# A change to a kernel

A Trainium2 kernel in Tile. Each change is traced through the code before it is run; then its result is given, and at the end why.

## The inputs

From the reference program:

~~~python
D_MODEL = 1024
BATCH = 1
SEQ = 512
DEPTH = 1
MEM_LEN = 256
HEAD_DIM = 64
N_MIXERS = 4
MIX_W = 256
Q_BLOCK = 128
NSA_HEADS = 4
NSA_KV_HEADS = 2
NSA_GROUP = NSA_HEADS // NSA_KV_HEADS
CMP_LEN = 32
CMP_STRIDE = 16
CMP_HID = 256
SEL_BLOCK = 64
SEL_TOPK = 8
WINDOW = 512
FORCE_SCORE = 1e4
SB_HEADS = 4
RNN_W = 256
RNN_BLOCKS = 4
RNN_BW = RNN_W // RNN_BLOCKS
CONV_W = 4
LRU_C = 8.0
MLA_HEADS = 4
MLA_Q_RANK = 192
MLA_KV_RANK = 128
MLA_NOPE = 64
MLA_ROPE = 32
MLA_V = 64
ROPE_THETA = 10000.0
X_HEADS = 4
X_HEAD_DIM = 128
N_GROUPS = 4
EXPERTS_PER_GROUP = 8
N_EXPERTS = N_GROUPS * EXPERTS_PER_GROUP
TOPK_IN_GROUP = 2
D_EXPERT = 512
EXPERT_CHUNK = 256
DN_ALPHA = (2.0 * DEPTH) ** 0.25
DN_BETA = (8.0 * DEPTH) ** -0.25
LN_EPS = 1e-5
RMS_EPS = 1e-6
IN_OFFSETS = tuple(int(o) for o in np.concatenate([[0], np.cumsum(IN_SPLITS)[:-1]]))
N_IN = sum(IN_SPLITS)
kernel_name = 'hybrid_nsa_sb_rglru_mla_hmoe_deepnorm'
~~~

The reference program's inputs, by name, type and shape:

~~~text
x: float32 [1, 512, 1024]
mem: float32 [1, 256, 1024]
w_in: float32 [1, 1024, 6764]
nsa_cmp_pos: float32 [1, 2, 32, 64]
nsa_cmp_w1: float32 [1, 2, 2048, 256]
nsa_cmp_w2: float32 [1, 2, 256, 64]
rnn_conv_w: float32 [1, 4, 256]
rnn_conv_b: float32 [1, 256]
rnn_ga_w: float32 [1, 4, 64, 64]
rnn_ga_b: float32 [1, 256]
rnn_gx_w: float32 [1, 4, 64, 64]
rnn_gx_b: float32 [1, 256]
rnn_lambda: float32 [1, 256]
mla_q_norm: float32 [1, 192]
mla_kv_norm: float32 [1, 128]
mla_w_uq: float32 [1, 192, 384]
mla_w_ukv: float32 [1, 128, 512]
w_branch: float32 [1, 4, 256, 1024]
w_out: float32 [1, 1024, 1024]
ln1_g: float32 [1, 1024]
ln1_b: float32 [1, 1024]
x_wq: float32 [1, 1024, 512]
x_wkv: float32 [1, 1024, 1024]
x_wo: float32 [1, 512, 1024]
ln2_g: float32 [1, 1024]
ln2_b: float32 [1, 1024]
moe_rg_w: float32 [1, 1024, 4]
moe_rg_b: float32 [1, 4]
moe_re_w: float32 [1, 1024, 32]
moe_re_b: float32 [1, 32]
moe_w_gu: float32 [1, 32, 1024, 1024]
moe_w_down: float32 [1, 32, 512, 1024]
ln3_g: float32 [1, 1024]
ln3_b: float32 [1, 1024]
~~~

## The kernel

This version passes the check below. Parts that the changes do not touch are left out, as marked.

~~~python
from contextlib import ExitStack
import numpy as np
import concourse.bass as bass
import concourse.bacc as bacc
import concourse.tile as tile
from concourse import mybir
from concourse.bass_utils import run_bass_kernel_spmd
F32 = mybir.dt.float32
F32R = mybir.dt.float32r
BF16 = mybir.dt.bfloat16
I32 = mybir.dt.int32
U32 = mybir.dt.uint32
AF = mybir.ActivationFunctionType
ALU = mybir.AluOpType
AX = mybir.AxisListType
PSUM = bass.MemoryType.PSUM
S = 512
D = 1024
NT = 4
NK = 8
E = 32
ALPHA = 2.0 ** 0.25
NEG = -1.0e30
SLOT = 64
SHARED = ((0, 0), (0, 1))
RW = 40
RING = 9, 3, 8, 4, 3, 4
IN_BUFS = 23
S_BUFS = 8
SW = 520
BR_BUFS = 4
_W = (256, 128, 128, 128, 128, 128, 128, 12, 256, 256, 256, 256, 256, 192, 128, 32, 4096)
_O = np.concatenate([[0], np.cumsum(_W)[:-1]]).astype(int)
(O_AQ, O_AKC, O_AVC, O_AKS, O_AVS, O_AKW, O_AVW, O_AG, O_BQ, O_BK, O_BV, O_CX, O_CG, O_DCQ, O_DCKV,
 O_DKR, O_MG) = [int(o) for o in _O]
N_IN = int(sum(_W))
T_KC, T_VC, T_Q0, T_Q1, T_KS, T_KW, T_MIX, T_BQ0, T_BQ1, T_BK0, T_BK1, T_CKV, T_CQ, T_X0, T_X1, T_G0, T_G1 = range(17)
def _r(a, n):
    return np.arange(a, a + n)
_TILES = [
# ... lines 41 to 46 left out
_C_IDENT = 0
_C_ALIBI = 128
_C_CAUSAL = _C_ALIBI + 512
_C_SB1 = _C_CAUSAL + 512
_C_SB0 = _C_SB1 + 128
_C_END = _C_SB0 + 128
_C_CMP = _C_END
_C_ROPE = _C_CMP + 512
_C_PERM = _C_ROPE + 512
_C_ALL = _C_PERM + 128
_M_IOTA = 0
_M_IDX = 0
_M_GRP = 256
_M_END = _M_GRP + 32
_M_TRI = _M_END
_M_ALL = _M_TRI + 128
_P_CONVW = 0
_P_CONVB = 8
_P_GAB = 10
_P_GXB = 12
_P_LAM = 14
_P_QN = 16
_P_KVN = 18
_P_POS = 19
_P_W2 = 51
_P_END = _P_W2 + 256
# ... lines 73 to 104 left out
def _ktiles(w, n):
    k, c = w.shape
    return np.ascontiguousarray(w.reshape(k // 128, 128, c // n, n).transpose(2, 1, 0, 3))
# ... lines 108 to 138 left out
    dn = g["moe_w_down"][0].reshape(E, 2, 2, 128, 2, 512)
# ... lines 140 to 168 left out
def f32(ap):
    return ap.bitcast(F32)
class K:
    def __init__(self, tc, a, dbg=None):
        self.tc, self.nc, self.a, self.dbg = tc, tc.nc, a, dbg or {}
        self.n = 0
    def t(self, pool, shape, dt=F32, tag=None, bufs=None):
        self.n += 1
        kw = {} if bufs is None else {"bufs": bufs}
        return pool.tile(shape, dt, tag=tag, name=f"{tag}_{self.n}", **kw)
    def pool(self, st, name, bufs=1, **kw):
        return st.enter_context(self.tc.tile_pool(name=name, bufs=bufs, **kw))
    def dump(self, name, ap):
        if name in self.dbg:
            self.nc.sync.dma_start(self.dbg[name], ap)
    def raw(self, src, wp=None):
        t = self.t(wp or self.wp, [128, 1024], F32, "raw", 3)
        self.nc.sync.dma_start(t, src)
        return t
    def split(self, h, l, src):
        self.nc.scalar.activation(h, src, AF.Copy)
        self.nc.vector.tensor_tensor(l, src, f32(h), op=ALU.subtract)
    def wsplit(self, src, pool=False, r=None, wp=None):
        r = self.raw(src, wp) if r is None else r
        h = self.t(wp or self.wp, [128, 1024], F32R, "wh", 2 if wp is None else 3)
        l = self.t(wp or self.wp, [128, 1024], F32R, "wl", 2 if wp is None else 3)
        self.nc.scalar.activation(h, r, AF.Copy)
        (self.nc.gpsimd if pool else self.nc.vector).tensor_tensor(l, r, f32(h), op=ALU.subtract)
        return h, l
    def recip(self, t):
        for i in range(0, t.shape[1], 128):
            self.nc.vector.reciprocal(t[:, i:i + 128], t[:, i:i + 128])
    def mm(self, out, lhsT, rhs, start, stop):
        self.nc.tensor.matmul(out, lhsT, rhs, start=start, stop=stop, skip_group_check=True)
    def mm3(self, out, pairs, start=True, stop=True):
        n = len(pairs)
        for s in range(3):
            for i, (lh, ll, rh, rl) in enumerate(pairs):
                self.mm(out, ll if s == 2 else lh, rl if s == 1 else rh, start and s == 0 and i == 0,
                        stop and s == 2 and i == n - 1)
    def build(self):
        with ExitStack() as st:
            self.base = self.pool(st, "base")
            self.ident = self.t(self.base, [128, 128], F32, "ident")
            with ExitStack() as sw:
                self.wp = self.pool(sw, "wp")
                self.front()
                self.right = self.pool(st, "right", side="right")
                self.mid(st)
            self.moe(st)
# ... lines 219 to 269 left out
    def cc(self, o, n):
        return self.cst[:, o - 128:o - 128 + n]
    def pp(self, o, n=1):
        return self.prm[:, o:o + n]
# ... lines 274 to 278 left out
        def weight(i, half):
            r, h, l = [z[:, 512 * half:512 * half + 512] for z in w[i]]
            nc.sync.dma_start(r, a["winf"][(T_KC, T_VC)[i]][:, 512 * half:512 * half + 512])
            nc.scalar.activation(h, r, AF.Copy)
            (nc.gpsimd if i else nc.vector).tensor_tensor(l, r, f32(h), op=ALU.subtract)
        def column(k):
            r = self.t(self.ip, [128, 512], F32, "in", IN_BUFS)
            nc.sync.dma_start(r, a["xT"][k])
            self.split(self.XH[:, k, :], self.XL[:, k, :], r)
# ... lines 288 to 298 left out
    def first_proj(self, w):
        ps = [self.t(self.ps, [128, 512], F32, "mm", 3) for _ in range(2)]
        for i in range(2):
            for k in range(NK):
                _, h, l = [z[:, 128 * k:128 * k + 128] for z in w[i]]
                for s, (x, y) in enumerate(((h, self.XH), (h, self.XL), (l, self.XH))):
                    self.mm(ps[i], x, y[:, k, :], k == 0 and s == 0, k == NK - 1 and s == 2)
        return ps
    def proj(self, t, r=None):
        h, l = self.wsplit(self.a["winf"][t], r=r)
        ps = self.t(self.ps, [128, 512], F32, "mm", 3)
        self.mm3(ps, [(h[:, 128 * k:128 * k + 128], l[:, 128 * k:128 * k + 128], self.XH[:, k, :], self.XL[:, k, :])
                      for k in range(NK)])
        return ps
    def copy_out(self, ps, tag=None, bufs=None):
        t = self.t(self.ip, [128, 512], F32, tag, bufs) if tag else self.t(self.fp, [128, SW], F32, "S", S_BUFS)[:, :512]
        self.nc.scalar.activation(t, ps, AF.Copy)
        return t
    def stack_q(self, ps, scales=(1.0, 1.0)):
        nc = self.nc
        out = []
        for i in range(2):
            own, oth = slice(64 * i, 64 * i + 64), slice(64 - 64 * i, 128 - 64 * i)
            s = self.t(self.ip, [128, 512], F32R, "in", IN_BUFS)
            nc.scalar.activation(s[own], ps[own], AF.Copy, scale=scales[i])
            nc.vector.scalar_tensor_tensor(s[oth], ps[own], scales[i], f32(s[own]), op0=ALU.mult, op1=ALU.subtract)
            out.append(s)
        return out
# ... lines 327 to 339 left out
    def nsa_gates(self):
        nc = self.nc
        p = self.t(self.ps, [128, 512], F32, "t", 2)
        for q in range(NT):
            nc.tensor.transpose(p[:, 128 * q:128 * q + 128], self.tmix[:, 128 * q:128 * q + 128], self.ident)
        g = self.t(self.cp, [128, 4, 12], F32, "g12")
        nc.scalar.activation(g, p.rearrange("p (q c) -> p q c", c=128)[:, :, 96:108], AF.Tanh, scale=0.5)
        nc.vector.tensor_scalar(g, g, 0.5, 0.5, op0=ALU.mult, op1=ALU.add)
        self.g12 = g
    def values(self):
        acc = [self.t(self.ps, [128, 512], F32, "mm", 3) for _ in range(3)] + [self.t(self.ps, [128, 512], F32, "o", 1)]
# ... lines 351 to 361 left out
    def gelu2(self, x, n):
        nc = self.nc
        s = self.stile()[:, :n]
        nc.scalar.activation(s, x, AF.Square)
        nc.vector.tensor_scalar(s, s, 0.044715, 1.0, op0=ALU.mult, op1=ALU.add)
        nc.vector.tensor_tensor(s, s, x, op=ALU.mult)
        nc.scalar.activation(s, s, AF.Tanh, scale=float(np.sqrt(2.0 / np.pi)))
        nc.vector.scalar_tensor_tensor(s, s, 1.0, x, op0=ALU.add, op1=ALU.mult)
        return s
    def stile(self):
        return self.t(self.fp, [128, SW], F32, "S", S_BUFS)
# ... lines 373 to 375 left out
        for i, src in enumerate(srcs):
# ... lines 377 to 396 left out
    def compress_hidden(self, c):
        ph = self.chid
        r = [[], []]
        for j in range(2):
            for i in range(2):
                t = self.t(self.ip, [128, 512], F32, "in", IN_BUFS)
                self.nc.sync.dma_start(t, self.a["w1"][2 * c + i][:, 512 * j:512 * j + 512])
                r[i].append(t)
        for j in range(4):
            for i in range(2):
                self.mm(ph[64 * i:64 * i + 64, 0:256], self.cw[i][c // 2][:, 4 * (c % 2) + j].rearrange("p g c -> p (g c)"),
                        r[i][j // 2][:, 256 * (j % 2):256 * (j % 2) + 256], c == 0 and j == 0, c == 3 and j == 3)
# ... lines 409 to 415 left out
        pt = self.t(self.ps, [128, 512], F32, "t", 2)
        for k in range(2):
            nc.tensor.transpose(pt[:, 128 * k:128 * k + 128], hid[:, 128 * k:128 * k + 128], self.ident)
        hT = self.stile()[:, :256].rearrange("p (k c) -> p k c", c=128)
# ... lines 420 to 461 left out
        pt = self.t(self.ps, [128, 512], F32, "t", 2)
# ... lines 463 to 466 left out
    def transposed(self, ptiles):
# ... lines 468 to 483 left out
        return sorted(out, key=lambda z: z[0])
    def softmax(self, score, bias, scale, gate=None):
        nc, fp = self.nc, self.fp
        sm = self.t(fp, [128, 2, 4], F32, "sm", 4)
        tiles = []
# ... lines 489 to 505 left out
    def score64(self, qs, kh, kl):
        def f(q):
            n = max(256, 128 * (q + 1))
            ps = self.t(self.ps, [128, 512], F32, "s", 2)
            for i, k in enumerate((kh, kl)):
                self.mm(ps[:, :n], qs[:, 128 * q:128 * q + 128], k[:, :n], i == 0, i == 1)
            return ps
        return f
    def pv(self, o, half, pts, vcol, start, stop):
        for kt, p in pts:
            self.mm(o[64 * half:64 * half + 64, 128 * kt:512], self.v[kt][:, vcol:vcol + 64], p,
                    start and kt == 0, stop and kt == NT - 1)
    def branch(self, o):
        h = self.t(self.fp, [128, 512], F32R, "brh", BR_BUFS)
        l = self.t(self.fp, [128, 512], F32R, "brl", BR_BUFS)
        self.split(h, l, o)
        return h, l
# ... lines 523 to 536 left out
    def sb_proj(self):
        qs = self.stack_q(self.proj(T_BQ0)) + self.stack_q(self.proj(T_BQ1))
        ks = self.stack_k(self.proj(T_BK0)) + self.stack_k(self.proj(T_BK1))
        return qs, ks
# ... lines 541 to 571 left out
        nc, fp, ip, ps = self.nc, self.fp, self.ip, self.ps
# ... lines 573 to 658 left out
                def score(q, qh=qh, ql=ql, kh=khs[h], kl=kls[h]):
                    n = max(256, 128 * (q + 1))
                    sp = self.t(ps, [128, 512], F32, "s", 2)
                    tk = slice(128 * q, 128 * q + 128)
                    self.mm3(sp[:, :n], [(qh[0:96, tk], ql[0:96, tk], kh[0:96, :n], kl[0:96, :n])])
                    return sp
# ... lines 665 to 774 left out
    def mixed(self, mix):
        nc = self.nc
        self.XH = self.t(self.base, [128, 8, 512], F32R, "XH")
        self.XL = self.t(self.base, [128, 8, 512], F32R, "XL")
        for d in range(8):
            nc.scalar.activation(self.XH[:, d, :], mix[d], AF.Copy, scale=0.5)
            nc.vector.scalar_tensor_tensor(self.XL[:, d, :], mix[d], 0.5, f32(self.XH[:, d, :]), op0=ALU.mult, op1=ALU.subtract)
    def load_ln(self, pool, name, tag=None, bufs=None):
        src = self.a[name]
        out = []
        for i in range(2):
            t = self.t(pool, [128, 1024], F32, tag[i] if tag else f"ln{i}", bufs)
            self.nc.gpsimd.dma_start(t, bass.AP(tensor=src.tensor, offset=src.offset + 1024 * i, ap=[[0, 128], [1, 1024]]))
            out.append(t)
        return out
    def residual(self, stat, q, ch, p, scale):
        z = self.xt[q][:, 512 * ch:512 * ch + 512]
        self.nc.vector.scalar_tensor_tensor(z, z, scale, p, op0=ALU.mult, op1=ALU.add, accum_out=stat[:, ch:ch + 1])
    def norm_whole(self, z, stat, scr):
        nc = self.nc
        c = lambda i: stat[:, i:i + 1]
        nc.vector.tensor_scalar(c(2), c(0), c(1), -1.0 / D, op0=ALU.add, op1=ALU.mult)
        nc.scalar.activation(scr, z, AF.Square, bias=c(2), accum_out=c(3))
        nc.vector.tensor_scalar(c(4), c(3), 1.0 / D, 1e-5, op0=ALU.mult, op1=ALU.add)
        nc.gpsimd.tensor_tensor(c(5), c(4), self.mhalf, op=ALU.pow)
    def norm_square(self, stat, q, ch, scr):
        c = lambda i: stat[:, i:i + 1]
        if ch == 0:
            self.nc.vector.tensor_scalar(c(6), c(0), -2.0 / D, None, op0=ALU.mult)
        cs = slice(512 * ch, 512 * ch + 512)
        self.nc.scalar.activation(scr, self.xt[q][:, cs], AF.Square, bias=c(6), accum_out=c(3 + ch))
    def norm_stats(self, stat, n=1):
        nc = self.nc
        c = lambda i: stat[:, i * n:i * n + n]
        nc.vector.tensor_tensor(c(2), c(0), c(1), op=ALU.add)
        nc.vector.tensor_scalar(c(2), c(2), -1.0 / D, None, op0=ALU.mult)
        nc.vector.tensor_tensor(c(7), c(2), c(6), op=ALU.subtract)
        nc.vector.tensor_tensor(c(7), c(7), c(7), op=ALU.mult)
        nc.vector.tensor_scalar(c(7), c(7), -1.0, 1e-5, op0=ALU.mult, op1=ALU.add)
        nc.vector.tensor_tensor(c(3), c(3), c(4), op=ALU.add)
        nc.vector.scalar_tensor_tensor(c(3), c(3), 1.0 / D, c(7), op0=ALU.mult, op1=ALU.add)
        nc.vector.tensor_copy(c(7), c(2))
        nc.gpsimd.tensor_tensor(c(5), c(3), self.mhalf.to_broadcast([128, n]), op=ALU.pow)
        nc.gpsimd.tensor_tensor(c(6), c(2), c(5), op=ALU.mult)
    def norm_apply(self, z, stat, gb):
        nc = self.nc
        c = lambda i: stat[:, i:i + 1]
        for h in range(2):
            cs = slice(512 * h, 512 * h + 512)
            nc.vector.scalar_tensor_tensor(z[:, cs], z[:, cs], c(2), gb[0][:, cs], op0=ALU.add, op1=ALU.mult)
            nc.vector.scalar_tensor_tensor(z[:, cs], z[:, cs], c(5), gb[1][:, cs], op0=ALU.mult, op1=ALU.add)
    def restore(self, mp, ps):
        nc = self.nc
        self.xt = [self.t(self.right, [128, 1024], F32, f"xt{q}", 1) for q in range(NT)]
        for ch in range(2):
            gb = []
            for i in range(2):
                p = self.t(ps, [128, 512], F32, "acc", 4)
                for k in range(4):
                    r = NK * i + 4 * ch + k
                    self.mm(p[:, 128 * k:128 * k + 128], self.gbt[:, r:r + 1].to_broadcast([128, 128]), self.ident, True, True)
                gb.append(p)
            cs = slice(512 * ch, 512 * ch + 512)
            for q in range(NT):
                z = self.xt[q][:, cs]
                nc.gpsimd.tensor_tensor(z, f32(self.XH[:, q, cs]), f32(self.XL[:, q, cs]), op=ALU.add)
                nc.vector.tensor_tensor(z, z, gb[0], op=ALU.mult)
                nc.vector.tensor_tensor(z, z, gb[1], op=ALU.add)
    def mid(self, outer):
        nc, a = self.nc, self.a
        self.xt = []
        for q in range(NT):
            t = self.t(self.right, [128, 1024], F32, f"xt{q}")
            nc.gpsimd.dma_start(t, a["x"][128 * q:128 * q + 128])
            self.xt.append(t)
        self.mhalf = self.t(self.right, [128, 1], F32, "mhalf1")
        nc.gpsimd.memset(self.mhalf, -0.5)
        self.mc = self.t(self.right, [128, _M_END], F32, "mc")
        nc.gpsimd.dma_start(self.mc, a["mcst"][:, :_M_END])
        self.ops = self.pool(outer, "ops", space=PSUM)
        with ExitStack() as st:
# ... lines 856 to 861 left out
            ml = self.t(mw, [128, 8, 256], F32R, "ml")
            gb = self.load_ln(mg, "ln1")
            stat = [self.t(mq, [128, 8], F32, "stat", 8) for _ in range(NT)]
            XH, XL = self.XH, self.XL
            with ExitStack() as sw:
                pre = self.pool(sw, "pre", side="right")
                for ch in range(2):
# ... lines 869 to 901 left out
            TH = self.t(self.base, [128, 8, 512], F32R, "XH")
            TL = self.t(self.base, [128, 8, 512], F32R, "XL")
# ... lines 904 to 919 left out
            def project(f):
                h, l = self.wsplit(a["wq"][f])
                p = self.t(ps, [128, 512], F32, "acc", 4)
                self.mm3(p, [(h[:, 128 * k:128 * k + 128], l[:, 128 * k:128 * k + 128], TH[:, k, :], TL[:, k, :])
                             for k in range(NK)])
                qh = self.t(mp, [128, 512], F32R, "qh", 3)
                ql = self.t(mp, [128, 512], F32R, "ql", 3)
                self.split(qh, ql, p)
                qs.append((qh, ql))
# ... lines 929 to 994 left out
            for q in range(NT):
                tk = slice(128 * q, 128 * q + 128)
                zT = self.t(self.wp, [128, 1024], F32, "raw", 3).rearrange("p (k c) -> p k c", c=128)
                for ch in range(2):
                    cs = slice(512 * ch, 512 * ch + 512)
                    p = self.t(ps, [128, 512], F32, "acc", 4)
                    self.mm3(p, [(oh[:, k, tk], ol[:, k, tk], wo[k][0][:, cs], wo[k][1][:, cs]) for k in range(4)])
                    with self.tc.high_priority():
                        self.residual(stat[q], q, ch, p, ALPHA)
                        self.norm_square(stat[q], q, ch, self.t(mq, [128, 1024], BF16, "sq")[:, :512])
                        p = self.t(ps, [128, 512], F32, "t", 2)
                        for k in range(4):
                            kk = 4 * ch + k
                            nc.tensor.transpose(p[:, 128 * k:128 * k + 128], self.xt[q][:, 128 * kk:128 * kk + 128], self.ident)
                        nc.scalar.activation(zT[:, 4 * ch:4 * ch + 4, :], p.rearrange("p (k c) -> p k c", c=128), AF.Copy)
                with self.tc.high_priority():
                    self.norm_stats(stat[q])
                    pl = self.t(ps, [128, 512], F32, "s" if q < NT - 1 else "t", 2)
                    for k in range(NK):
                        self.mm(pl[:RW, :128], rw[:, k, :], zT[:, k, :], k == 0, k == NK - 1)
                    lt = self.t(mq, [128, 128], F32, "lt", 2)
                    nc.vector.tensor_copy(lt[:RW], pl[:RW, :128])
                    nc.tensor.transpose(pl[:, 128:128 + RW], lt[:RW], self.ident[:RW, :RW])
                    self.route(mq, q, pl[:, 128:128 + RW], pl[:, 256:256 + E], rb, stat[q])
                z = self.xt[q]
                nc.scalar.activation(z, z, AF.Identity, scale=stat[q][:, 5:6], bias=stat[q][:, 6:7])
                nc.scalar.activation(self.XH[:, q, :], z, AF.Copy)
                for ch in range(2):
                    cs = slice(512 * ch, 512 * ch + 512)
                    (nc.vector if q == NT - 1 and ch else nc.gpsimd).tensor_tensor(self.XL[:, q, cs], z[:, cs], f32(self.XH[:, q, cs]), op=ALU.subtract)
    def route_init(self, mq, tri):
        rp = self.right
        self.tri = self.t(rp, [128, 256], BF16, "tri")
        self.nc.gpsimd.dma_start(tri, self.a["mcst"][:, _M_TRI:_M_ALL])
        self.nc.vector.tensor_copy(self.tri[:, 0:128], tri)
        self.nc.vector.memset(self.tri[:, 128:256], 1.0)
        self.ones = tri
        self.nc.vector.memset(tri, 1.0)
        self.asg = [self.t(rp, [128, E], BF16, f"asg{q}") for q in range(NT)]
        self.cum = [self.t(rp, [128, E], BF16, f"cum{q}") for q in range(NT)]
        self.rk = [self.t(rp, [128, 2], F32, f"rk{q}") for q in range(NT)]
        self.sids = self.t(rp, [128, 2 * NT], F32, "sids")
        self.sid = [self.sids[:, 2 * q:2 * q + 2] for q in range(NT)]
        self.w = self.t(rp, [128, 4, 2], F32, "w")
        self.lg4 = self.t(rp, [128, 4, RW], F32, "lg4")
        self.mx4 = self.t(rp, [128, 4, 2, 8], F32, "mx4")
        self.eidx = [self.t(rp, [128, 2], F32, f"eidx{q}") for q in range(NT)]
        self.cnt = self.t(rp, [128, 1], I32, "cnti")
    def router_weights(self, mid, mp, ps, rw, rb, gbt):
        nc = self.nc
        bw = self.t(mid, [128, 512], F32, "PT", 4)[:, :8 * RW].rearrange("p (k c) -> p k c", c=RW)
        sw = self.t(mp, [128, 2, RW], F32, "sw")
        nc.vector.tensor_tensor(bw, rw, gbt[:, 8:16].unsqueeze(2).to_broadcast([128, 8, RW]), op=ALU.mult)
        nc.vector.tensor_tensor(rw, rw, gbt[:, 0:8].unsqueeze(2).to_broadcast([128, 8, RW]), op=ALU.mult)
        for i, w in enumerate((rw, bw)):
            nc.vector.tensor_reduce(sw[:, i], w.rearrange("p k c -> p c k"), axis=AX.X, op=ALU.add)
        p = self.t(ps, [128, 512], F32, "s", 2)
        self.mm(p[:, :2 * RW], self.ones, sw.rearrange("p a c -> p (a c)"), True, True)
        nc.vector.tensor_copy(rb[:, 0], p[:, 0:RW])
        nc.vector.tensor_tensor(rb[:, 1], rb[:, 1], p[:, RW:2 * RW], op=ALU.add)
    def route(self, mp, q, logits, pr, rb, stat):
        nc = self.nc
        io = self.mc[:, _M_IOTA:_M_IOTA + E]
# ... lines 1058 to 1079 left out
        rk, sid = self.rk[q], self.sid[q]
# ... lines 1081 to 1083 left out
        nc.vector.scalar_tensor_tensor(sid, ei, float(SLOT), rk, op0=ALU.mult, op1=ALU.add)
# ... lines 1085 to 1090 left out
    def route_weights(self, mp, ps):
        nc = self.nc
        gl, mx, w = self.lg4[:, :, 0:4], self.mx4, self.w
        sc = self.t(mp, [128, 3, 4], F32, "wsc")
        c = lambda i: sc[:, i].unsqueeze(2)
        p = self.t(ps, [128, 512], F32, "s", 2)
        self.mm(p[:, 0:E], self.tri[:, 128:256], self.cum[NT - 1], True, True)
        nc.vector.tensor_reduce(sc[:, 0, 0:1], p[:, 0:E], axis=AX.X, op=ALU.max)
        nc.vector.tensor_copy(self.cnt, sc[:, 0, 0:1])
        nc.vector.tensor_tensor(gl, gl, mx[:, :, 0, 0:1].to_broadcast([128, 4, 4]), op=ALU.subtract)
        nc.scalar.activation(gl, gl, AF.Exp)
        nc.vector.tensor_tensor(c(0), mx[:, :, 1, 1:2], mx[:, :, 1, 0:1], op=ALU.subtract)
        nc.scalar.activation(c(0), c(0), AF.Exp)
        nc.vector.tensor_reduce(sc[:, 1], gl, axis=AX.X, op=ALU.add)
        nc.vector.scalar_tensor_tensor(c(2), c(0), 1.0, c(1), op0=ALU.add, op1=ALU.mult)
        nc.vector.reciprocal(w[:, :, 0:1], c(2))
        nc.vector.tensor_tensor(w[:, :, 1:2], w[:, :, 0:1], c(0), op=ALU.mult)
    def onehots(self, rel, n):
        nc = self.nc
        oh = [self.t(self.m0, [128, 256], F32R, f"oh{q}")[:, :n] for q in range(NT)]
        io = self.mc[:, _M_IOTA:_M_IOTA + n]
        for q in range(NT):
            t = self.t(self.m0, [128, 256], F32, "wt", 3)[:, :n]
            nc.vector.tensor_scalar(t, io, rel[q][:, 0:1], None, op0=ALU.is_equal)
            nc.vector.scalar_tensor_tensor(oh[q], io, rel[q][:, 1:2], t, op0=ALU.is_equal, op1=ALU.add)
        return oh
    def weigh(self, rel, n):
        nc = self.nc
        io = self.mc[:, _M_IOTA:_M_IOTA + n]
        wo = [self.t(self.m0, [128, 256], F32, f"oh{q}")[:, :n] for q in range(NT)]
        for q in range(NT):
            t = [self.t(self.m0, [128, 256], F32, "wt", 3)[:, :n] for _ in range(2)]
            for j in range(2):
                nc.vector.tensor_scalar(t[j], io, rel[q][:, j:j + 1], self.w[:, q, j:j + 1], op0=ALU.is_equal, op1=ALU.mult)
            nc.vector.tensor_tensor(wo[q], t[0], t[1], op=ALU.add)
        return wo
    def gather(self, ps, oh, n, dst, first=False):
        blocks = [self.t(ps, [128, 2, 256], F32, "acc", 4) for _ in range(4)] if first else None
        order = [(q, b) for q in range(NT) for b in range(4)] if first else [(q, b) for b in range(4) for q in range(NT)]
        p = None
        for q, b in order:
            if first:
                p = blocks[b]
            elif q == 0:
                p = self.t(ps, [128, 2, 256], F32, "s", 2)
            for i in range(2):
                d = 2 * b + i
                for j, xs in enumerate((self.XH, self.XL)):
                    self.mm(p[:, i, :n], xs[:, q, 128 * d:128 * d + 128], oh[q], q == 0 and i == 0 and j == 0, q == NT - 1 and j == 1)
            if q == NT - 1:
                for k, t in enumerate(dst):
                    w = t.shape[2]
                    for d in (2 * b, 2 * b + 1):
                        self.nc.scalar.activation(t[:, d, :], p[:, d - 2 * b, w * k:w * k + w], AF.Identity,
                                                  scale=self.gbt[:, d:d + 1], bias=self.gbt[:, NK + d:NK + d + 1])
    def slots(self, mp, ps, wo, cols):
        nc = self.nc
        n = cols.stop - cols.start
        pt = self.t(ps, [128, 512], F32, "s", 2)
        for q in range(NT):
            nc.tensor.transpose(pt[:n, 128 * q:128 * q + 128], wo[q][:, cols], self.ident)
        ohT = self.t(mp, [128, 512], F32R, "ohT", 2)
        ws = self.t(mp, [128, 1], F32, "ws", 3)
        nc.scalar.activation(ohT[:n], pt[:n], AF.Copy, accum_out=ws[:n])
        nc.vector.tensor_scalar(ohT[:n], pt[:n], 0.0, None, op0=ALU.not_equal)
        return ohT, ws
    def combine(self, ps, rows, ohT, yh, yl, last=None, scale=1.0):
        n = 0
        for ch in range(2):
            cs = slice(512 * ch, 512 * ch + 512)
            for q in range(NT):
                p = self.t(ps, [128, 512], F32, "acc", 4) if last is not None and n % 3 else self.t(ps, [128, 512], F32, "s", 2)
                n += 1
                self.mm(p, ohT[:rows, 128 * q:128 * q + 128], yh[:rows, cs], True, False)
                self.mm(p, ohT[:rows, 128 * q:128 * q + 128], yl[:rows, cs], False, True)
                z = self.xt[q][:, cs]
                if last is None:
                    self.nc.vector.scalar_tensor_tensor(z, z, scale, p, op0=ALU.mult, op1=ALU.add)
                else:
                    self.residual(last[0][q], q, ch, p, 1.0)
                    last[1](q, ch)
    def halves(self, mp):
        t = self.t(mp, [128, 1024], F32, "hh", 1)
        return t[:, :512], t[:, 512:]
    def chunk(self, src):
        self.cn += 1
        if self.cn - 1 in self.once:
            pool, tag = self.once[self.cn - 1]
            t = self.t(pool, [128, 1024], F32, tag, 1)
            self.nc.sync.dma_start(t, src)
            return t
        i = self.ci % sum(RING)
        self.ci += 1
        for pool, n in zip(self.rings, RING):
            if i < n:
                break
            i -= n
        t = self.t(pool, [128, 1024], F32, "ring", n)
        self.nc.sync.dma_start(t, src)
        return t
    def load_pair(self, p):
        a = self.a
        gu = [[], []]
        dn = [[], []]
        for k in range(NK):
            for i in range(2):
                gu[i].append(self.chunk(a["gu"][2 * p + i, k]))
        for k in range(4):
            for i in range(2):
                dn[i].append(self.chunk(a["dn"][2 * p + i, k]))
        return gu, dn
    def hidden(self, ps, xg, gu, tag):
        pg = [self.t(ps, [128, 512], F32, tag, 4 if tag == "acc" else 2) for _ in range(2)]
        for k in range(NK):
            for ch in range(2):
                for i in (1, 0):
                    self.mm(pg[ch][64 * i:64 * i + 64], xg[:, k, 64 * i:64 * i + 64],
                            gu[i][k][:, 512 * ch:512 * ch + 512], k == 0, k == NK - 1)
        return pg
    def down(self, mp, ps, pg, ws, dn, last=False):
        nc = self.nc
        h, hT = self.halves(mp)
        with self.tc.high_priority():
            nc.scalar.activation(h, pg[0], AF.Silu)
            nc.vector.tensor_tensor(h, h, pg[1], op=ALU.mult)
            pt = self.t(ps, [128, 512], F32, "s", 2)
            for k in range(4):
                nc.tensor.transpose(pt[:, 128 * k:128 * k + 128], h[:, 128 * k:128 * k + 128], self.ident)
            nc.scalar.activation(hT, pt, AF.Copy)
        py = [self.t(ps, [128, 512], F32, "t", 2) for _ in range(2)]
        for ch in range(2):
            for k in range(4):
                for i in (1, 0):
                    self.mm(py[ch][64 * i:64 * i + 64], hT[:, 128 * k + 64 * i:128 * k + 64 * i + 64],
                            dn[i][2 * ch + k // 2][:, 512 * (k % 2):512 * (k % 2) + 512], k == 0, k == 3)
        yh = self.t(self.m2, [128, 1024], F32R, "yh", 1)
        yl = self.t(self.m2, [128, 1024], F32R, "yl", 1)
        for ch in range(2):
            cs = slice(512 * ch, 512 * ch + 512)
            if last:
                nc.vector.tensor_scalar(yh[:, cs], py[ch], ws, None, op0=ALU.mult)
            else:
                nc.scalar.activation(yh[:, cs], py[ch], AF.Copy, scale=ws)
            nc.vector.scalar_tensor_tensor(yl[:, cs], py[ch], ws, f32(yh[:, cs]), op0=ALU.mult, op1=ALU.subtract)
        return yh, yl
    def overflow(self, m1, mp, ps):
        nc, tc, a = self.nc, self.tc, self.a
        most = nc.values_load(self.cnt[0:1, 0:1], min_val=0, max_val=S)
        with tc.If(most > SLOT):
            off = self.t(mp, [128, 1], F32, "off")
            eid = self.t(mp, [128, 1], F32, "eid")
            nc.vector.memset(off, 0.0)
            with tc.For_i(SLOT, most, SLOT):
                nc.vector.tensor_scalar(off, off, float(SLOT), None, op0=ALU.add)
                nc.vector.memset(eid, 0.0)
                with tc.For_i(0, E, 1) as e:
                    self.overflow_expert(m1, mp, ps, off, eid, a["gu"][bass.ds(e, 1)], a["dn"][bass.ds(e, 1)])
                    nc.vector.tensor_scalar(eid, eid, 1.0, None, op0=ALU.add)
    def overflow_expert(self, m1, mp, ps, off, eid, gu, dn):
# ... lines 1250 to 1256 left out
        xg = self.t(mp, [128, 8, 128], F32, "xg", 2)[:, :, :SLOT]
        self.gather(ps, oh, SLOT, [xg])
        wo = self.weigh(rel, SLOT)
        ohT, ws = self.slots(m1, ps, wo, slice(0, SLOT))
        def stream(src, n, parts):
            for c in range(n):
                w = self.t(self.m2, [128, 1024], F32, ("yh", "yl")[c % 2], 1)
                nc.sync.dma_start(w, src[0, c])
                for i in range(2):
                    out, lhs, start, stop = parts(c, i)
                    self.mm(out[:SLOT], lhs, w[:, 512 * i:512 * i + 512], start, stop)
        pg = [self.t(ps, [128, 512], F32, "acc", 4) for _ in range(2)]
        stream(gu, NK, lambda c, i: (pg[i], xg[:, c, :], c == 0, c == NK - 1))
        h, hT = self.halves(mp)
        nc.scalar.activation(h[:SLOT], pg[0][:SLOT], AF.Silu)
        nc.vector.tensor_tensor(h[:SLOT], h[:SLOT], pg[1][:SLOT], op=ALU.mult)
        pt = self.t(ps, [128, 512], F32, "s", 2)
        for k in range(4):
            nc.tensor.transpose(pt[:, SLOT * k:SLOT * k + SLOT], h[:SLOT, 128 * k:128 * k + 128], self.ident[:SLOT, :SLOT])
        nc.scalar.activation(hT[:, :4 * SLOT], pt[:, :4 * SLOT], AF.Copy)
        py = [self.t(ps, [128, 512], F32, "t", 2) for _ in range(2)]
        stream(dn, 4, lambda c, i: (py[c // 2], hT[:, SLOT * (2 * (c % 2) + i):SLOT * (2 * (c % 2) + i) + SLOT],
                                    c % 2 + i == 0, c % 2 + i == 2))
        yh = self.t(self.m2, [128, 1024], F32R, "yh", 1)
        yl = self.t(self.m2, [128, 1024], F32R, "yl", 1)
        for ch in range(2):
            cs = slice(512 * ch, 512 * ch + 512)
            nc.scalar.activation(yh[:SLOT, cs], py[ch][:SLOT], AF.Copy, scale=ws[:SLOT])
            nc.vector.scalar_tensor_tensor(yl[:SLOT, cs], py[ch][:SLOT], ws[:SLOT], f32(yh[:SLOT, cs]), op0=ALU.mult, op1=ALU.subtract)
        self.combine(ps, SLOT, ohT, yh, yl)
    def moe(self, st):
        nc, ps = self.nc, self.ops
        self.ci = 0
        pool = lambda name: self.pool(st, name, reuse_waits="tile")
        rings = [pool(f"ring{c}") for c in "FEC"]
        self.m0 = pool("moe0")
        rings.append(pool("ringD"))
        self.m2 = pool("moe2")
        mp = m1 = pool("moe1")
        self.rings = [self.ringA, pool("ringB")] + rings[2:] + [rings[1], rings[0]]
        self.once = {13: (self.m2, "yh"), 14: (self.m2, "yl"), 15: (mp, "hh")}
        self.once.update({16 + q: (self.right, f"xt{q}") for q in range(NT)})
        self.cn = 0
        n = E // 2
        def prep(qd):
            if qd:
                nc.vector.tensor_scalar(self.sids, self.sids, -256.0, None, op0=ALU.add)
            oh = self.onehots(self.sid, 256)
            xg = [self.t(mp, [128, 8, 128], F32, "xg", 2) for _ in range(2)]
            self.gather(ps, oh, 256, xg, qd == 0)
            return xg
        def slots(b):
            return self.slots(m1, ps, wo, slice(128 * b, 128 * b + 128))
        wts = {0: self.load_pair(0)}
        xgs = prep(0)
        done = None
        for p in range(n):
            if p + 1 < n:
                wts[p + 1] = self.load_pair(p + 1)
            gu, dn = wts.pop(p)
            if done is not None:
                self.combine(ps, 128, *done, scale=ALPHA if p == 1 else 1.0)
            if p == n // 2 - 1:
                self.overflow(m1, mp, ps)
            pg = self.hidden(ps, xgs[p % 2], gu, "acc" if p else "t")
            if p == 0:
                self.route_weights(m1, ps)
                for q in range(NT):
                    self.dump(f"sid{q}", self.sid[q])
                    self.dump(f"wt{q}", self.w[:, q])
                wo = self.weigh(self.sid, 256)
                ohT, ws = slots(0)
            if p % 2 == 0:
                following = slots(1)
            elif p + 1 < n:
                xgs = prep((p + 1) // 2)
                wo = self.weigh(self.sid, 256)
                following = slots(0)
            done = (ohT, *self.down(mp, ps, pg, ws, dn, p == n - 1))
            if p == 0:
                self.restore(m1, ps)
                for q in range(NT):
                    self.dump(f"x2_{q}", self.xt[q])
            ohT, ws = following
        gb = self.load_ln(mp, "ln3", ("xg", "xg"), 2)
        sums = self.t(mp, [128, 32], F32, "stat")
        stat = [sums.rearrange("p (i q) -> p q i", q=NT)[:, q] for q in range(NT)]
        def finish(q, ch):
            self.norm_square(stat[q], q, ch, self.t(mp, [128, 2048], BF16, "hh", 1)[:, :512])
            if ch == 0:
                return
            if q == NT - 1:
                self.norm_stats(sums, NT)
                for h in range(2):
                    for q in range(NT):
                        output(q, h)
        def output(q, h):
            cs = slice(512 * h, 512 * h + 512)
            z, g, b = self.xt[q][:, cs], gb[0][:, cs], gb[1][:, cs]
            mean, rstd, shift = [stat[q][:, i:i + 1] for i in (7, 5, 6)]
            if (h, q) in SHARED:
                nc.scalar.activation(z, z, AF.Identity, scale=rstd, bias=shift)
                nc.gpsimd.tensor_tensor(z, z, g, op=ALU.mult)
                nc.gpsimd.tensor_tensor(z, z, b, op=ALU.add)
            else:
                nc.vector.scalar_tensor_tensor(z, z, mean, g, op0=ALU.add, op1=ALU.mult)
                nc.vector.scalar_tensor_tensor(z, z, rstd, b, op0=ALU.mult, op1=ALU.add)
            nc.sync.dma_start(self.a["out"][128 * q:128 * q + 128, cs], z)
        self.combine(ps, 128, *done, (stat, finish))
_IN = ("cst", "mcst", "x", "xT", "winf", "wv", "wing", "wbr", "wout", "wq", "wk", "wxv", "memT", "wxo", "ln1", "ln2", "ln3",
       "rw", "rb", "gbt", "gu", "dn", "w1", "prm", "wsm")
def kernel(**inputs):
    arrays = _prep(inputs)
    nc = bacc.Bacc("TRN2", target_bir_lowering=False, num_devices=1)
    a = {n: nc.dram_tensor(n, arrays[n].shape, F32, kind="ExternalInput").ap() for n in _IN}
    a["out"] = nc.dram_tensor("out", (S, D), F32, kind="ExternalOutput").ap()
    with tile.TileContext(nc, schedule_with_timeline_sim=True) as tc:
        K(tc, a).build()
    r = run_bass_kernel_spmd(nc, [arrays], core_ids=[0])
    return r.results[0]["out"].reshape(1, S, D)
~~~

## The check

Each version is built for the chip and then run in the instruction-level simulator with its race detector on. The run must end, and the outputs must be finite and agree with the reference within bounds. A version can fail by a data race, a semaphore race, a deadlock, NaN or inf, wrong values, a read of memory that it has not written, or a refusal by the build. The simulator fills memory that was never written with NaN and refuses most reads of bytes that still belong to an earlier tile. Tile gives a tile its slot at its first write; tiles of one tag take their slots in the order in which the code first writes them, while other ready work may be reordered; a deadlock over slots is found when the kernel is built.

## Change 1, to the kernel above

~~~diff
--- before.py
+++ after.py
@@ -823,23 +823,25 @@
             cs = slice(512 * h, 512 * h + 512)
             nc.vector.scalar_tensor_tensor(z[:, cs], z[:, cs], c(2), gb[0][:, cs], op0=ALU.add, op1=ALU.mult)
             nc.vector.scalar_tensor_tensor(z[:, cs], z[:, cs], c(5), gb[1][:, cs], op0=ALU.mult, op1=ALU.add)
-    def restore(self, mp, ps):
+    def gains(self, ps, ch):
+        out = []
+        for i in range(2):
+            p = self.t(ps, [128, 512], F32, "acc", 4)
+            for k in range(4):
+                r = NK * i + 4 * ch + k
+                self.mm(p[:, 128 * k:128 * k + 128], self.gbt[:, r:r + 1].to_broadcast([128, 128]), self.ident, True, True)
+            out.append(p)
+        return out
+    def restore(self, gb):
         nc = self.nc
         self.xt = [self.t(self.right, [128, 1024], F32, f"xt{q}", 1) for q in range(NT)]
         for ch in range(2):
-            gb = []
-            for i in range(2):
-                p = self.t(ps, [128, 512], F32, "acc", 4)
-                for k in range(4):
-                    r = NK * i + 4 * ch + k
-                    self.mm(p[:, 128 * k:128 * k + 128], self.gbt[:, r:r + 1].to_broadcast([128, 128]), self.ident, True, True)
-                gb.append(p)
             cs = slice(512 * ch, 512 * ch + 512)
             for q in range(NT):
                 z = self.xt[q][:, cs]
-                nc.gpsimd.tensor_tensor(z, f32(self.XH[:, q, cs]), f32(self.XL[:, q, cs]), op=ALU.add)
-                nc.vector.tensor_tensor(z, z, gb[0], op=ALU.mult)
-                nc.vector.tensor_tensor(z, z, gb[1], op=ALU.add)
+                (nc.gpsimd if q < 2 else nc.vector).tensor_tensor(z, f32(self.XH[:, q, cs]), f32(self.XL[:, q, cs]), op=ALU.add)
+                nc.vector.tensor_tensor(z, z, gb[ch][0], op=ALU.mult)
+                nc.vector.tensor_tensor(z, z, gb[ch][1], op=ALU.add)
     def mid(self, outer):
         nc, a = self.nc, self.a
         self.xt = []
@@ -1021,7 +1023,7 @@
                 nc.scalar.activation(self.XH[:, q, :], z, AF.Copy)
                 for ch in range(2):
                     cs = slice(512 * ch, 512 * ch + 512)
-                    (nc.vector if q == NT - 1 and ch else nc.gpsimd).tensor_tensor(self.XL[:, q, cs], z[:, cs], f32(self.XH[:, q, cs]), op=ALU.subtract)
+                    nc.gpsimd.tensor_tensor(self.XL[:, q, cs], z[:, cs], f32(self.XH[:, q, cs]), op=ALU.subtract)
     def route_init(self, mq, tri):
         rp = self.right
         self.tri = self.t(rp, [128, 256], BF16, "tri")
@@ -1155,30 +1157,24 @@
         nc.vector.tensor_scalar(ohT[:n], pt[:n], 0.0, None, op0=ALU.not_equal)
         return ohT, ws
     def combine(self, ps, rows, ohT, yh, yl, last=None, scale=1.0):
-        n = 0
-        for ch in range(2):
+        def step(ch, q, p):
             cs = slice(512 * ch, 512 * ch + 512)
-            for q in range(NT):
-                p = self.t(ps, [128, 512], F32, "acc", 4) if last is not None and n % 3 else self.t(ps, [128, 512], F32, "s", 2)
-                n += 1
-                self.mm(p, ohT[:rows, 128 * q:128 * q + 128], yh[:rows, cs], True, False)
-                self.mm(p, ohT[:rows, 128 * q:128 * q + 128], yl[:rows, cs], False, True)
-                z = self.xt[q][:, cs]
-                if last is None:
-                    self.nc.vector.scalar_tensor_tensor(z, z, scale, p, op0=ALU.mult, op1=ALU.add)
-                else:
-                    self.residual(last[0][q], q, ch, p, 1.0)
-                    last[1](q, ch)
+            self.mm(p, ohT[:rows, 128 * q:128 * q + 128], yh[:rows, cs], True, False)
+            self.mm(p, ohT[:rows, 128 * q:128 * q + 128], yl[:rows, cs], False, True)
+            z = self.xt[q][:, cs]
+            if last is None:
+                self.nc.vector.scalar_tensor_tensor(z, z, scale, p, op0=ALU.mult, op1=ALU.add)
+            else:
+                self.residual(last[0][q], q, ch, p, 1.0)
+                last[1](q, ch)
+        for i in range(2 * NT):
+            p = self.t(ps, [128, 512], F32, "acc", 4) if last is not None and i % 3 else self.t(ps, [128, 512], F32, "s", 2)
+            step(i // NT, i % NT, p)
+            yield
     def halves(self, mp):
         t = self.t(mp, [128, 1024], F32, "hh", 1)
         return t[:, :512], t[:, 512:]
     def chunk(self, src):
-        self.cn += 1
-        if self.cn - 1 in self.once:
-            pool, tag = self.once[self.cn - 1]
-            t = self.t(pool, [128, 1024], F32, tag, 1)
-            self.nc.sync.dma_start(t, src)
-            return t
         i = self.ci % sum(RING)
         self.ci += 1
         for pool, n in zip(self.rings, RING):
@@ -1188,6 +1184,26 @@
         t = self.t(pool, [128, 1024], F32, "ring", n)
         self.nc.sync.dma_start(t, src)
         return t
+    def load_first(self):
+        a = self.a
+        src = []
+        for p in range(2):
+            src += [a["gu"][2 * p + i, k] for k in range(NK) for i in range(2)]
+            src += [a["dn"][2 * p + i, k] for k in range(4) for i in range(2)]
+        ring = [j for j in range(len(src)) if j not in self.once]
+        got = {}
+        for j in ring[:20] + [16, 17, 13, 14, 18] + ring[20:31] + [19, 15] + ring[31:]:
+            if j in self.once:
+                pool, tag = self.once[j]
+                got[j] = self.t(pool, [128, 1024], F32, tag, 1)
+                self.nc.sync.dma_start(got[j], src[j])
+            else:
+                got[j] = self.chunk(src[j])
+        w = {}
+        for p in range(2):
+            c = [got[24 * p + j] for j in range(24)]
+            w[p] = [c[0:16:2], c[1:16:2]], [c[16::2], c[17::2]]
+        return w
     def load_pair(self, p):
         a = self.a
         gu = [[], []]
@@ -1199,24 +1215,26 @@
             for i in range(2):
                 dn[i].append(self.chunk(a["dn"][2 * p + i, k]))
         return gu, dn
-    def hidden(self, ps, xg, gu, tag):
-        pg = [self.t(ps, [128, 512], F32, tag, 4 if tag == "acc" else 2) for _ in range(2)]
-        for k in range(NK):
-            for ch in range(2):
-                for i in (1, 0):
-                    self.mm(pg[ch][64 * i:64 * i + 64], xg[:, k, 64 * i:64 * i + 64],
-                            gu[i][k][:, 512 * ch:512 * ch + 512], k == 0, k == NK - 1)
-        return pg
-    def down(self, mp, ps, pg, ws, dn, last=False):
+    def hidden(self, pg, xg, gu, k):
+        for ch in range(2):
+            for i in (1, 0):
+                self.mm(pg[ch][64 * i:64 * i + 64], xg[:, k, 64 * i:64 * i + 64],
+                        gu[i][k][:, 512 * ch:512 * ch + 512], k == 0, k == NK - 1)
+    def activate(self, mp, ps, pg, fill):
         nc = self.nc
         h, hT = self.halves(mp)
         with self.tc.high_priority():
             nc.scalar.activation(h, pg[0], AF.Silu)
             nc.vector.tensor_tensor(h, h, pg[1], op=ALU.mult)
-            pt = self.t(ps, [128, 512], F32, "s", 2)
+        fill()
+        pt = self.t(ps, [128, 512], F32, "s", 2)
+        with self.tc.high_priority():
             for k in range(4):
                 nc.tensor.transpose(pt[:, 128 * k:128 * k + 128], h[:, 128 * k:128 * k + 128], self.ident)
             nc.scalar.activation(hT, pt, AF.Copy)
+        return hT
+    def down(self, ps, hT, ws, dn, last=False):
+        nc = self.nc
         py = [self.t(ps, [128, 512], F32, "t", 2) for _ in range(2)]
         for ch in range(2):
             for k in range(4):
@@ -1283,7 +1301,8 @@
             cs = slice(512 * ch, 512 * ch + 512)
             nc.scalar.activation(yh[:SLOT, cs], py[ch][:SLOT], AF.Copy, scale=ws[:SLOT])
             nc.vector.scalar_tensor_tensor(yl[:SLOT, cs], py[ch][:SLOT], ws[:SLOT], f32(yh[:SLOT, cs]), op0=ALU.mult, op1=ALU.subtract)
-        self.combine(ps, SLOT, ohT, yh, yl)
+        for _ in self.combine(ps, SLOT, ohT, yh, yl):
+            pass
     def moe(self, st):
         nc, ps = self.nc, self.ops
         self.ci = 0
@@ -1296,7 +1315,6 @@
         self.rings = [self.ringA, pool("ringB")] + rings[2:] + [rings[1], rings[0]]
         self.once = {13: (self.m2, "yh"), 14: (self.m2, "yl"), 15: (mp, "hh")}
         self.once.update({16 + q: (self.right, f"xt{q}") for q in range(NT)})
-        self.cn = 0
         n = E // 2
         def prep(qd):
             if qd:
@@ -1307,37 +1325,47 @@
             return xg
         def slots(b):
             return self.slots(m1, ps, wo, slice(128 * b, 128 * b + 128))
-        wts = {0: self.load_pair(0)}
+        engines = self.tc.manual_schedule(engines={nc.tensor.engine, nc.sync.engine})
+        engines.__enter__()
+        wts = self.load_first()
         xgs = prep(0)
         done = None
         for p in range(n):
-            if p + 1 < n:
+            work = iter(()) if done is None else self.combine(ps, 128, *done, scale=ALPHA if p == 1 else 1.0)
+            if p == n // 2:
+                ohT, ws = slots(p % 2)
+                for _ in work:
+                    pass
+                self.overflow(m1, mp, ps)
+            if 0 < p < n - 1:
                 wts[p + 1] = self.load_pair(p + 1)
             gu, dn = wts.pop(p)
-            if done is not None:
-                self.combine(ps, 128, *done, scale=ALPHA if p == 1 else 1.0)
-            if p == n // 2 - 1:
-                self.overflow(m1, mp, ps)
-            pg = self.hidden(ps, xgs[p % 2], gu, "acc" if p else "t")
+            pg = [self.t(ps, [128, 512], F32, "acc" if p else "t", 4 if p else 2) for _ in range(2)]
+            for k in range(NK):
+                self.hidden(pg, xgs[p % 2], gu, k)
+                if p and k == 3 and p != n // 2:
+                    ohT, ws = slots(p % 2)
+                if k >= (2 if p != 1 else 5):
+                    next(work, None)
+            gb = []
+            def fill():
+                if p == 0:
+                    gb.append(self.gains(ps, 0))
+                for _ in work:
+                    pass
+            hT = self.activate(mp, ps, pg, fill)
             if p == 0:
+                gb.append(self.gains(ps, 1))
                 self.route_weights(m1, ps)
-                for q in range(NT):
-                    self.dump(f"sid{q}", self.sid[q])
-                    self.dump(f"wt{q}", self.w[:, q])
                 wo = self.weigh(self.sid, 256)
                 ohT, ws = slots(0)
-            if p % 2 == 0:
-                following = slots(1)
-            elif p + 1 < n:
+            if p % 2 and p + 1 < n:
                 xgs = prep((p + 1) // 2)
                 wo = self.weigh(self.sid, 256)
-                following = slots(0)
-            done = (ohT, *self.down(mp, ps, pg, ws, dn, p == n - 1))
+            done = (ohT, *self.down(ps, hT, ws, dn, p == n - 1))
             if p == 0:
-                self.restore(m1, ps)
-                for q in range(NT):
-                    self.dump(f"x2_{q}", self.xt[q])
-            ohT, ws = following
+                self.restore(gb)
+        engines.__exit__(None, None, None)
         gb = self.load_ln(mp, "ln3", ("xg", "xg"), 2)
         sums = self.t(mp, [128, 32], F32, "stat")
         stat = [sums.rearrange("p (i q) -> p q i", q=NT)[:, q] for q in range(NT)]
@@ -1362,7 +1390,8 @@
                 nc.vector.scalar_tensor_tensor(z, z, mean, g, op0=ALU.add, op1=ALU.mult)
                 nc.vector.scalar_tensor_tensor(z, z, rstd, b, op0=ALU.mult, op1=ALU.add)
             nc.sync.dma_start(self.a["out"][128 * q:128 * q + 128, cs], z)
-        self.combine(ps, 128, *done, (stat, finish))
+        for _ in self.combine(ps, 128, *done, (stat, finish)):
+            pass
 _IN = ("cst", "mcst", "x", "xT", "winf", "wv", "wing", "wbr", "wout", "wq", "wk", "wxv", "memT", "wxo", "ln1", "ln2", "ln3",
        "rw", "rb", "gbt", "gu", "dn", "w1", "prm", "wsm")
 def kernel(**inputs):
~~~

### Trace

1. The hunks in order, without judgement.
- `restore`: gain matmuls move to `gains(ps, ch)`, with two "acc" tiles per call. The first add splits between gpsimd (q<2) and vector.
- Router tail: the last XL half moves from vector to gpsimd. It is SBUF only.
- `combine` becomes a generator. The "s"/"acc" choice is now `i % 3`, and each trip ends in a `yield`.
- `chunk` loses `once`. `load_first` emits pairs 0 and 1 in a hand order over tags "ring", "xt0..3", "yh", "yl", "hh".
- `hidden` does one k per call. `activate` holds the Silu, the `fill()` and the transposes ("s"). `down` keeps py ("t") and yh/yl.
- `overflow_expert`: drains the generator.
- `moe`: `manual_schedule` covers tensor and sync. `overflow` moves from p == n//2-1 to p == n//2. `slots` moves into the pair that uses it, and `combine` trips interleave with `hidden`.
- Last combine: drained by a loop.

2. `load_first` indices. `src` has 48 entries, with 24 per pair. `once` keys are 13 to 19, so `ring` has 41 entries: 0..12 and 20..47. The order covers ring[:20] (0..12, 20..26), then 16, 17, 13, 14, 18, then ring[20:31] (27..37), then 19, 15, then ring[31:] (38..47). Every j appears once. `c[0:16:2]` gives eight gate/up chunks with i=0, `c[1:16:2]` the i=1 ones, and `c[16::2]`, `c[17::2]` four down chunks each, which matches `load_pair`. The indices close.

3. Can the sync queue block itself? `sum(RING)` is 31. Positions 31..40 (j 38..47) reuse positions 0..9, that is j 0..9, read by `hidden` of pair 0 at k 0..4. All 24 chunks of pair 0 stand at or before position 30 or in `once`, so they are issued earlier. At p=1, `load_pair(2)` takes positions 41..64, whose old holders are positions 10..33: the end of pair 0, all 16 gate/up chunks of pair 1, and j=40. The readers are `hidden(0)`, `down(0)`, `hidden(1)` and `down(1)`, none of which needs pair 2. The same offset holds for a middle pair. No cycle arises here.

4. The `once` slots. j=15 in "hh" is read at k=7 of `hidden` for p=0, then `halves` takes "hh" in `activate`. j=13 and 14 in "yh"/"yl" are read at k=6 and 7, before `down` writes yh. j=16..19 in xt0..3 are read by `down(0)`, and `restore(gb)` stands after it. Each reader is written before the next tile of its tag.

5. PSUM at p=0. The first gather takes four "acc" tiles, pg takes two "t", and `gains(ps, 0)` plus `gains(ps, 1)` take the four "acc" once the gather's ACT copies are done. `py` takes "t" after the Silu and the multiply have read pg. At p=1 pg takes the two "acc" of `gb[0]`, freed by `restore` on vector, which waits only for `down(0)` and the XH/XL data. No later PE work is needed, so this closes.

6. Generators. At p=1 `next(work, None)` runs for k = 5, 6, 7, giving three trips, and `fill` drains the other five. At p=2 it runs for k 2..7, giving six, and `fill` drains two. All eight trips read yh/yl before `down` writes the next ones. `fill` is called at once, so the closure sees the current `work` and `p`. At p=8 `work` is drained before `overflow`. Nothing is lost.

7. New operands. gpsimd in `restore` and in the router reads XH, XL and xt, all SBUF. The multiplies by `gb` in PSUM stay on vector, with one PSUM tensor input each. The Trainium skill's PSUM page bars GpSimd from PSUM, and none of these touches it.

8. The moved `overflow`: which tiles are live there now? n = E//2 = 16, so the call stands at p = 8, ahead of `self.hidden(pg, xgs[p % 2], gu, k)` of that trip. At p=7, `if p % 2 and p + 1 < n:` ran `xgs = prep((p + 1) // 2)`, that is prep(4), which wrote `xg = [self.t(mp, [128, 8, 128], F32, "xg", 2) for _ in range(2)]`. Both "xg" slots are therefore taken. `xgs[0]` is read by `hidden` at p=8 and `xgs[1]` by `hidden` at p=9. Both reads come after `overflow`.

9. What does `overflow_expert` ask for? Its printed line is `xg = self.t(mp, [128, 8, 128], F32, "xg", 2)[:, :, :SLOT]`, followed by `self.gather(ps, oh, SLOT, [xg])`, which writes it. `mp` is the same pool, since `overflow(m1, mp, ps)` is called with `mp = m1 = pool("moe1")`. This is a third "xg" tile over two slots. Its first write needs a release of `xgs[0]`, whose last reader is `hidden` at p=8.

10. Could `hidden(8)` run before the block? The `tc.If` block is scheduled as one unit and its instructions cannot interleave with outside ones. The tensor engine is also held to written order by `manual_schedule(engines={nc.tensor.engine, ...})`, and `hidden(8)` is written after the block. So the block waits for `hidden(8)`, and `hidden(8)` waits behind the block. Whether any expert overflows at run time does not matter, since slots are settled in the build.

11. Did the old place have the same count? It was p=7 before `hidden(7)`. prep(3)'s `xgs[0]` had been read by `hidden(6)`, so one slot was free, and prep(4) came after. `following = slots(1)` had also run at p=6.

12. A second holder: tags oh0..3 in `m0`, written without a bufs argument from a pool opened with the default of 1. `wo = self.weigh(self.sid, 256)` at p=7 writes them. At p=8 only `slots(0)` has read them, while `ohT, ws = slots(p % 2)` at p=9 reads them again. In between, `wo = self.weigh(rel, SLOT)` in `overflow_expert` needs the same single slots. That is an independent cycle of the same kind.

13. Remaining places. `slots` inside `hidden` at k==3 takes one "s" and an "ohT" of two; the other ohT belongs to `done`, which frees after `fill`. The end section runs after `engines.__exit__`, with the loads into "xg" after `hidden(15)`. The left-out parts of `overflow_expert` do not alter the two printed allocations.

14. Weighing. Steps 9 and 12 are certain on every schedule, and the build meets them before any value is computed. Nothing else traced fails. The forecast is a deadlock over slots found while building, at the overflow block of p=8.

Verdict before the run: it deadlocks (chance of passing: 4 in 100).

### Result

The version deadlocked.

~~~text
DeadlockException: Deadlock detected!
Tile oh0_1563_7309 (needed by I-7263, BassTileConditionalBlock from kernel.py::1257) is waiting for a slot of tag 'oh0' of pool 'moe0' (bufs=1); all of that tag's slots are held by oh0_1530_7160.
If the tiles on a line above must be live at the same time, raise bufs= for their tag or give some of them another tag.
  line 1402, in kernel: with tile.TileContext(nc, schedule_with_timeline_sim=True) as tc:
~~~

## Trying a fix

Step 12 found this: `oh0_1563_7309` is the overflow block's tile of tag 'oh0', and `oh0_1530_7160` is the p=7 weights tile that `slots(p % 2)` at p=9 still reads. Step 9 names the parallel "xg" cycle. Moving the call to `p == n // 2` caused both.

~~~diff
--- before.py
+++ after.py
@@ -1333,5 +1333,5 @@
         for p in range(n):
             work = iter(()) if done is None else self.combine(ps, 128, *done, scale=ALPHA if p == 1 else 1.0)
-            if p == n // 2:
+            if p == n // 2 - 1:
                 ohT, ws = slots(p % 2)
                 for _ in work:
@@ -1344,5 +1344,5 @@
             for k in range(NK):
                 self.hidden(pg, xgs[p % 2], gu, k)
-                if p and k == 3 and p != n // 2:
+                if p and k == 3 and p != n // 2 - 1:
                     ohT, ws = slots(p % 2)
                 if k >= (2 if p != 1 else 5):
~~~

At p=7 the early `slots(1)` is the last reader of the p=5 weights, and `hidden(6)` has released one "xg". Draining `work` first frees one "ohT" and yh/yl. The second edit keeps `slots(1)` from running twice and restores `slots(0)` at p=8. `load_pair(8)` stands after the block, and `load_pair(7)` needs only earlier readers. The remaining risk is a hidden fault in the manual order around the block or in left-out lines; passing is likely. Chance of passing: 80 in 100.

The patched version passed the check.

The run confirms that with the overflow block at p=7 no slot cycle is left and the values agree; the patched version was not run on a chip. The patch cures the fault and gives up only the move of the block to p=8. `load_pair(8)` is now written after the block; in the kernel before the change and in change 1 it was written before it. Both hunks ran together and neither was tested alone. The other place to mend, the skip at k == 3, is mended.

## Why change 1 failed

The deciding rule is this: a tile of a one-slot tag keeps its slot until every reader has run, and the overflow block is one unit in the order. So, with the tensor engine, which does these reads, held to written order by `manual_schedule`, no reader of a live `oh0` tile may be written after the block.

Before the change, `following = slots(1)` at p=6 had finished the readers before the block at p=7, and `xgs[0]` had been read.

On a chip. The build stops while the instructions are being ordered, so no program exists and nothing reaches a chip.

The trace in hindsight. The forecast before the run was right, and step 12 decided it. Step 9's "xg" cycle is a second fault, by the code only: the message does not name it, and it was not run alone. The patched version lacks both.

Steps 2, 3 and 6 hold when recounted: 41 ring entries, 31 slots, positions 10..33 for pair 2, and three and six combine trips. Step 12 took the block's request as `wo`; `gather` uses an earlier `oh`, likely made by `onehots` in left-out lines, with the same tags.

To carry over. When a block that is scheduled as a unit moves along a software-pipelined loop, list for each tag it allocates the tiles that still have a reader written after the new place, and check that they leave enough slots for the block's own tiles. Where those readers are held behind the block, as `manual_schedule` holds the tensor engine's here, this means for a one-slot tag that no reader of the earlier tile may be written after the block; for a two-slot tag such as "xg", at most one earlier tile may still be waiting for a reader if the block needs one slot.
